# Two-layer transformer trunk with top-k masked attention, layer norms and embedding gates

A Trainium2 kernel in Tile, and a series of changes to it. Each change is traced through the code, then its result is given.

The kernel keeps 512 tokens transposed in SBUF as sixteen 128-row blocks, held in `F`, and splits the operands of its large products into a high and a low float32r part so that `mm3` forms a product from three matmuls. Weights stream through the three-slot `raw` and `wh`/`wl` tags, and `Ahead` prepares two items in advance while ScalarE and VectorE do the splitting. TensorE follows the order in which the code is traced, and the eight PSUM banks are eight single-slot tags. Small VectorE and ScalarE jobs wait as pieces in the queue `bg`, from which `pumped` takes one at a fixed interval of matmul steps. Tile derives the semaphores from the traced reads and writes and lets a new tile of a tag wait until the old one is released.

## The inputs

The reference program's inputs, by name, type and shape:

~~~text
x: float32 [1, 512, 2048]
p: float32 [2, 1, 512, 256]
positions: int32 [1, 512]
w_in_a: float32 [1, 2048, 6224]
w_o_a: float32 [1, 2048, 2048]
w_kv_b: float32 [2048, 1024]
w_in_b: float32 [1, 2048, 4096]
w_o_b: float32 [1, 2048, 2048]
ln_g: float32 [2, 2048]
ln_b: float32 [2, 2048]
w_ple: float32 [2, 256, 2048]
w_ple_gate: float32 [2, 2048, 2048]
~~~

## The kernel

This version passes the check below. Parts that the changes do not touch are left out, as marked.

~~~python
import math
from collections import deque
from contextlib import ExitStack
import concourse.bass as bass
import concourse.tile as tile
from concourse import mybir
from concourse._compat import with_exitstack
from concourse.masks import make_identity
F32 = mybir.dt.float32
F32R = mybir.dt.float32r
I32 = mybir.dt.int32
AF = mybir.ActivationFunctionType
ALU = mybir.AluOpType
PSUM = bass.MemoryType.PSUM
DRAM = bass.MemoryType.DRAM
T = 512
H = T // 2
D = 2048
NK = D // 128
NSEL = 128
ALPHA = 4.0 ** 0.25
HSCALE = 128.0 ** -0.5
FILL = -3.0e38
GONE = -3.4e38
MASK = -1.0e30
C_Q, C_K, C_V, C_G, C_IQ, C_IK = 0, 2048, 2560, 3072, 5120, 6144
HALF_SWAP_16 = [i ^ 16 for i in range(32)]
HALF_SWAP_8 = [i ^ 8 if i < 16 else i for i in range(32)]
def _split_bits(value, bits):
    m, e = math.frexp(value)
    return math.ldexp(math.floor(m * (1 << bits)), e - bits)
TWO_PI_PARTS = []
# ... lines 33 to 37 left out
def run(gen):
    for _ in gen:
        pass
def steps(gen, n):
    for _ in range(n):
        next(gen, None)
def interleave(main, n_main, fill, n_fill, lead=0):
    steps(fill, lead)
    done = 0
    for i, _ in enumerate(main, 1):
        steps(fill, n_fill * i // n_main - done)
        done = n_fill * i // n_main
    run(fill)
def merge(*gens):
    gens = list(gens)
    while gens:
        for g in list(gens):
            if next(g, gens) is gens:
                gens.remove(g)
            else:
                yield
# ... lines 59 to 75 left out
):
# ... lines 77 to 80 left out
        def __init__(self, engine):
            self.engine_ = engine
        def __getattr__(self, name):
            method = getattr(self.engine_, name)
            if not callable(method):
                return method
            def call(*args, **kw):
                ins = method(*args, **kw)
                if pinned[0]:
                    tc.keep_in_program_order(ins)
                return ins
            return call
    act, dve, pool = (Paced(e) for e in (nc.scalar, nc.vector, nc.gpsimd))
    pool = nc.gpsimd
    top = ctx.enter_context(tc.tile_pool(name="top", bufs=1))
    dram = ctx.enter_context(tc.tile_pool(name="dram", bufs=1, space=DRAM))
    psum = ctx.enter_context(tc.tile_pool(name="psum", bufs=1, space=PSUM))
    ctx.enter_context(tc.manual_schedule(engines={nc.tensor.engine}))
    def bank(i, name="ps"):
        return psum.tile([128, 512], F32, name=name, tag=f"bank{i}")
    def split(hi, lo, src, eng=dve):
        act.activation(hi, src, AF.Copy)
        eng.tensor_tensor(lo, src, hi.bitcast(F32), ALU.subtract)
    def mm3(out, a, b, start, stop):
        pe.matmul(out, a[0], b[0], start=start, stop=False)
        pe.matmul(out, a[0], b[1], start=False, stop=False)
        pe.matmul(out, a[1], b[0], start=False, stop=stop)
    ident = top.tile([128, 128], F32, name="ident")
    make_identity(nc, ident)
    lnc = top.tile([128, 2, 2, NK], F32, name="lnc")
    neg = top.tile([128, 128], F32R, name="neg")
    tri = top.tile([128, 128], F32R, name="tri")
    XH = [top.tile([128, T], F32R, name=f"xh{k}") for k in range(NK)]
    XL = [top.tile([128, T], F32R, name=f"xl{k}") for k in range(NK)]
    F = [top.tile([128, 4, T], F32, name=f"f{c}") for c in range(4)]
    def fblock(n):
        return F[n // 4][:, n % 4]
    zeros = XL[15][:, :128]
    dve.memset(fblock(0)[:, :128], 0.0)
    dve.tensor_copy(zeros, fblock(0)[:, :128])
    spun = bank(7, "spun")
    for _ in range(11):
        pe.matmul(spun[:, :128], zeros, zeros, start=True, stop=True)
    def plain(kb):
        return XH[kb], XL[kb]
    units = []
    def add_job(src, c0, n=512, nk=NK, strassen=False):
        if n <= 128:
            units.extend((src.rearrange("(k p) n -> p k n", p=128)[:, k : k + 8, c0 : c0 + n],) for k in (0, 8))
            return
        step = nk // 2
        for k in range(step):
            a, b = (k, k + step) if strassen else (2 * k, 2 * k + 1)
            units.append((src, a, b, c0, n))
    raws = deque()
    halves = []
    sent = [0]
    def next_raw():
        while sent[0] < len(units) and len(raws) < 3:
            raw = top.tile([128, 2, 512], F32, name="raw", tag="raw", bufs=3)
            unit = units[sent[0]]
            if len(unit) == 1:
                _, k, n = unit[0].shape
            else:
                k, n = 2, unit[-1]
            raw = raw.rearrange("p a n -> p (a n)")[:, : k * n].rearrange("p (k n) -> p k n", k=k)
            if len(unit) == 1:
                nc.sync.dma_start(raw, unit[0])
            else:
                src, a, b, c0, n = unit
                rows = src.rearrange("(k p) n -> p k n", p=128)
                step = b - a
                if sent[0] < 2:
                    for i, cut in enumerate(((0, H if sent[0] else NSEL, T), (0, T))):
                        for lo, hi in zip(cut, cut[1:]):
                            halves.append((raw[:, i, lo:hi], rows[:, a + i * step, c0 + lo : c0 + hi]))
                    if len(halves) == 6:
                        for n in (1, 3, 4, 2, 5, 0):
                            nc.sync.dma_start(*halves[n])
                else:
                    nc.sync.dma_start(raw, rows[:, a : b + 1 : step, c0 : c0 + n])
            raws.append(raw)
            sent[0] += 1
        return raws.popleft()
    class Ahead:
        def __init__(self, items, n):
            self.items, self.n, self.waiting = items, n, deque()
        def prime(self):
            while len(self.waiting) < self.n:
                it = next(self.items, None)
                if it is None:
                    break
                self.waiting.append(it)
            return self
        def __next__(self):
            self.prime()
            it = next(self.items, None)
            if it is not None:
                self.waiting.append(it)
            return self.waiting.popleft()
    def weight_parts():
        return tuple(top.tile([128, 512], F32R, name=n, tag=n, bufs=3) for n in ("wh", "wl"))
    def plain_items(jobs):
        for n, nk in jobs:
            if n <= 128:
                for k in range(0, nk, 4):
# ... lines 187 to 190 left out
                    split(*four, raw[:, k % 8 : k % 8 + 4])
                    yield from zip(*([w[:, a] for a in range(4)] for w in four))
                continue
            for _ in range(nk // 2):
                raw = next_raw()
                for a in range(2):
                    wh, wl = weight_parts()
                    split(wh[:, :n], wl[:, :n], raw[:, a])
                    yield wh, wl
    def first_items():
        for k2 in range(NK // 2):
            x = next_raw()
            if k2:
                for a in range(2):
                    split(*plain(2 * k2 + a), x[:, a])
            if k2 == 2:
                for small, src in ((posi, pos.broadcast_to([128, T])), (rc, rope_c), (lnc, ln_c)):
                    tc.keep_in_program_order(nc.sync.dma_start(small, src))
            for c in range(2):
                raw = next_raw()
                if k2 == 0 and c:
                    split(*(part[:, :NSEL] for part in plain(0)), x[:, 0, :NSEL])
                for a in range(2):
                    wh, wl = weight_parts()
                    if k2 == c == 0:
                        cuts = ((NSEL, T), (0, H), (H, T)) if a == 0 else ((0, T),) * 2
                        for n, (lo, hi) in enumerate(cuts):
                            parts, src = (plain(a), x) if n == 0 else ((wh, wl), raw)
                            hp, lp = (part[:, lo:hi] for part in parts)
                            if n == 0:
                                dve.tensor_copy(hp, src[:, a, lo:hi])
                            else:
                                act.activation(hp, src[:, a, lo:hi], AF.Copy)
                            dve.tensor_tensor(lp, src[:, a, lo:hi], hp.bitcast(F32), ALU.subtract)
                    else:
                        split(wh, wl, raw[:, a])
                    yield wh, wl
    def plain_stream(*jobs):
        return Ahead(plain_items(jobs), 2)
    def gemm_w(items, get, banks, n=512, order=range(NK)):
        for i, kb in enumerate(order):
            wh, wl = next(items)
            x = get(kb)
            for j, out in enumerate(banks):
                a, b = j * 128, min(n, (j + 1) * 128)
                mm3(out[: b - a], (wh[:, a:b], wl[:, a:b]), x, i == 0, i == len(order) - 1)
                yield
    PAIRED = [(c, k) for k in range(4) for c in (0, 1)] + [(c, k) for c in (0, 1) for k in range(4, 8)]
    def gemm_two(items, get, two):
        for c, k2 in PAIRED:
            for kb in (2 * k2, 2 * k2 + 1):
                wh, wl = next(items)
                for j, out in enumerate(two[c]):
                    a, b = j * 128, (j + 1) * 128
                    mm3(out, (wh[:, a:b], wl[:, a:b]), get(kb), kb == 0, kb == NK - 1)
                    yield
    def gemm_x(items, get, banks):
        for kb in range(NK):
            w = next(items)
            xh, xl = get(kb)
            for t, out in enumerate(banks):
                s = slice(t * 128, (t + 1) * 128)
                mm3(out, (xh[:, s], xl[:, s]), w, kb == 0, kb == NK - 1)
                yield
    bg = deque()
    def paced(fn, *args):
        pinned[0] = True
        fn(*args)
        pinned[0] = False
    def one():
        paced(bg.popleft())
    def pumped(gen, every=1):
        for i, _ in enumerate(gen):
            if bg and i % every == 0:
                one()
            yield
    def drain():
        while bg:
            one()
    def strassen_items(widths, wp):
        units = [n for n in widths for _ in range(NK // 2)]
        def prepare(n):
            raw = next_raw()
            rows = n // 256
            q = raw.rearrange("p a (b n) -> p (a b) n", b=2)
            two = [q[:, i].rearrange("p (j c) -> p j c", j=rows) for i in range(4)]
            st = wp.tile([128, 4 * H], F32, name="st", tag="st", bufs=2)[:, : 2 * n]
            st = st.rearrange("p (j i c) -> p j i c", j=rows, i=4)
            dve.tensor_tensor(st[:, :, 0], two[0], two[2], ALU.add)
            dve.tensor_tensor(st[:, :, 2], two[1], two[0], ALU.subtract)
            return q, two, st
        ready = prepare(units[0])
        for u, n in enumerate(units, 1):
            q, two, st = ready
            s1, s2, s3, s4 = (st[:, :, i] for i in range(4))
            dve.tensor_tensor(s2, s1, two[1], ALU.subtract)
            dve.tensor_tensor(s4, two[3], s2, ALU.subtract)
            rows = n // 256
            for j in range(rows):
                wh = top.tile([128, 512], F32R, name="wh", tag="wh", bufs=3)
                wl = top.tile([128, 512], F32R, name="wl", tag="wl", bufs=3)
                sh = wp.tile([128, 4, 128], F32R, name="sh", tag="sh", bufs=3)
                sl = wp.tile([128, 4, 128], F32R, name="sl", tag="sl", bufs=3)
                qh, ql = (w.rearrange("p (b c) -> p b c", b=4)[:, 0:3] for w in (wh, wl))
                split(qh, ql, q[:, 1:4, j * 128 : (j + 1) * 128])
                split(sh, sl, st[:, j])
                if j == rows - 1 and u < len(units):
                    ready = prepare(units[u])
                yield [(qh[:, i], ql[:, i]) for i in range(3)] + [(sh[:, i], sl[:, i]) for i in range(4)]
    def strassen_stream(widths, wp):
        return Ahead(strassen_items(widths, wp), 2)
    def product_banks(first):
        return [bank((first + i) % 8, f"m{i}").rearrange("p (j t) -> p j t", j=2) for i in range(7)]
    def gemm_s(items, C3, M):
        rows = M[0].shape[1]
        for k in range(NK // 2):
            b11, t1 = ((XH[k][:, s], XL[k][:, s]) for s in (slice(0, H), slice(H, T)))
            b21, b22 = ((XH[k + 8][:, s], XL[k + 8][:, s]) for s in (slice(0, H), slice(H, T)))
            t2, t3, t4 = ((C3[k][0][:, i], C3[k][1][:, i]) for i in range(3))
            for j in range(rows):
                pinned[0] = k == j == 0
                a11, a22, a12, s1, s2, s3, s4 = next(items)
                pinned[0] = False
                terms = ((a11, b11), (a12, b21), (s2, t2), (s3, t3), (s1, t1), (s4, b22), (a22, t4))
                for i, (a, b) in enumerate(terms):
                    first, final = (j == 0, j == 1) if rows == 2 else (i % 2 == 0, i % 2 == 1 or i == 6)
                    mm3(M[i][:, j], a, b, k == 0 and first, k == NK // 2 - 1 and final)
                    yield
    def quarter(x, i, j0=0, rows=2):
        j = j0 + rows * (i % 2 == 0)
        t = H * (i in (1, 2))
        return x[:, j : j + rows, t : t + H]
    def combine(wp, M, dst):
        m1, m2, m6, m7, m5, m3, m4 = M
        u = wp.tile([128, 2, H], F32, name="u", tag="u", bufs=1)[:, : m1.shape[1]]
        c11, c22, c12, c21 = (dst(i) for i in range(4))
        pinned[0] = True
        act.activation(u, m1, AF.Copy)
        act.activation(c21, m7, AF.Copy)
        act.activation(c12, m5, AF.Copy)
        dve.tensor_tensor(c11, m2, u, ALU.add)
        dve.tensor_tensor(u, m6, u, ALU.add)
        pinned[0] = False
        def onto(c):
            dve.tensor_tensor(c, c, u, ALU.add)
        def rest():
            dve.tensor_tensor(c22, c12, c21, ALU.add)
            dve.tensor_tensor(c12, m3, c12, ALU.add)
            dve.tensor_tensor(c21, c21, m4, ALU.subtract)
        paced(rest)
        return [lambda c=c: onto(c) for c in (c12, c21, c22)]
    def build_plain(k):
        for n in (k, k + 8):
            split(*plain(n), fblock(n))
    def stream_sums(k, tf, t1, C3):
        x0, x1 = fblock(k), fblock(k + 8)
        b21, b22 = x1[:, 0:H], x1[:, H:T]
        def sums():
            dve.tensor_tensor(t1, x0[:, H:T], x0[:, 0:H], ALU.subtract)
            dve.tensor_tensor(tf[:, 1], b22, x0[:, H:T], ALU.subtract)
            dve.tensor_tensor(tf[:, 0], b22, t1, ALU.subtract)
            dve.tensor_tensor(tf[:, 2], tf[:, 0], b21, ALU.subtract)
        return [sums, lambda: split(*C3[k], tf)]
    def turn_first(k, t1):
        split(XH[k][:, H:T], XL[k][:, H:T], t1)
    def first_chunk(gemm, TF, T1, C3, stream):
# ... lines 357 to 374 left out
    def c3_tiles(wp, ks):
        return [tuple(wp.tile([128, 3, H], F32R, name=f"c3{s}{k}") for s in "hl") for k in ks]
    PAIRS = [n for k in range(8) for n in (k, k + 8)]
# ... lines 378 to 387 left out
    PARTS = [512, 512, 512, 256, 256]
    LAST_PARTS = [512, 512, 512, 256, 128, 128]
    def add_parts(src, parts, first=0):
        for i, n in enumerate(parts):
            if i >= first:
                add_job(src, sum(parts[:i]), n)
    def add_finish(layer, w_o):
        add_parts(w_o, PARTS)
        add_job(pT[layer], 0, nk=2)
        for c in range(4):
            add_job(w_ple[layer], c * 512, nk=2)
        units.extend((w_ple_gate[layer], 2 * k, 2 * k + 1, c * 512, 512) for c, k in PAIRED)
        add_parts(w_ple_gate[layer], LAST_PARTS if layer else PARTS, 2)
# ... lines 401 to 405 left out
    x2 = dram.tile([D, T], F32, name="x2")
# ... lines 407 to 415 left out
    def rope_tables(wk, Ct, St, inv, sgn, posf):
        ang = wk.tile([128, T], F32, name="ang", tag="ang", bufs=2)
        kk = wk.tile([128, T], F32, name="kk", tag="kk", bufs=2)
# ... lines 419 to 438 left out
    spin = [0]
    def spare(name, first=4):
        spin[0] = (spin[0] + 1) % 3
        return bank(first + spin[0], name)
    def mm_banks(name):
        return [bank(j, name) for j in range(4)]
    ss = tc.tile_pool
    pa_ = ExitStack()
    pa = pa_.enter_context(ss(name="pa", bufs=1))
    am = [pa.tile([128, 128 * (i + 1)], F32, name=f"am{i}") for i in range(4)]
    pq_ = ExitStack()
    pq = pq_.enter_context(ss(name="pq", bufs=1))
    Cq = pq.tile([128, T], F32, name="Cq")
    Sq = pq.tile([128, T], F32, name="Sq")
    def all_items():
        yield from first_items()
        yield from plain_items([(80, NK), *[(512, NK)] * 10])
    items = Ahead(all_items(), 2)
    pi_ = ExitStack()
    ip = pi_.enter_context(ss(name="pi", bufs=1, side="right"))
    Ci = ip.tile([128, T], F32, name="Ci")
    Si = ip.tile([128, T], F32, name="Si")
    B1 = ip.tile([128, T], F32R, name="B1")
    B2 = ip.tile([128, T], F32R, name="B2")
    iws = ip.tile([128, 3, 16], F32, name="iws")
    stacks = {}
    rc = ip.tile([128, 4], F32, name="rc")
    posi = ip.tile([128, T], I32, name="posi")
    posf = ip.tile([128, T], F32, name="posf")
    LATE = T - NSEL
    late = slice(NSEL, T)
    def index_piece(c, j, rw):
        sa = ip.tile([128, LATE], F32R, name=f"sa{c}{j}")
        sb = ip.tile([128, LATE], F32R, name=f"sb{c}{j}")
        stacks[8 * c + 2 * j], stacks[8 * c + 2 * j + 1] = sa, sb
        def turn():
            sw = ip.tile([128, LATE], F32, name="isw", tag="isw", bufs=2)
            dve.stream_shuffle(sw, rw, HALF_SWAP_8)
            dve.tensor_tensor(sw, sw, Si[:, late], ALU.mult)
            dve.tensor_tensor(rw, rw, Ci[:, late], ALU.mult)
            dve.tensor_tensor(rw, rw, sw, ALU.add)
        def stack():
            act.activation(sa[0:64], rw[0:64], AF.Copy)
            act.activation(sb[64:128], rw[64:128], AF.Copy)
            dve.tensor_tensor(sa[64:128], rw[0:64], sa[0:64].bitcast(F32), ALU.subtract)
            dve.tensor_tensor(sb[0:64], rw[64:128], sb[64:128].bitcast(F32), ALU.subtract)
        bg.extend((turn, stack))
    def index_chunk(c, banks):
        for j in range(4):
            rw = ip.tile([128, LATE], F32, name="irw", tag="irw", bufs=4)
            act.activation(rw, banks[j], AF.Copy)
            index_piece(c, j, rw)
    def signs():
        trf = ip.tile([128, 128], F32, name="trf")
        pool.memset(trf, -1.0)
        dve.tensor_copy(neg, trf)
        pool.affine_select(out=trf, in_=trf, pattern=[[-1, 128]], compare_op=ALU.is_ge, fill=0.0, base=0, channel_multiplier=1)
        dve.tensor_copy(tri, trf)
    def late_plain(kb):
        return tuple(x[:, late] for x in plain(kb))
    def late_banks(where):
        return [bank(b, "iq")[:, :LATE] for b in where]
    def first_pair(banks):
        for k2 in range(NK // 2):
            for outs, get in zip(banks, (late_plain, plain)):
                for kb in (2 * k2, 2 * k2 + 1):
                    wh, wl = next(items)
                    for j, out in enumerate(outs):
                        s = slice(j * 128, (j + 1) * 128)
                        mm3(out, (wh[:, s], wl[:, s]), get(kb), kb == 0, kb == NK - 1)
                        yield
    bg.append(signs)
    bg.append(lambda: dve.tensor_copy(posf, posi))
    for table in ((Ci, Si, rc[:, 0:1], rc[:, 1:2]), (Cq, Sq, rc[:, 2:3], rc[:, 3:4])):
        bg.extend(rope_tables(ip, *table, posf))
    banks = late_banks((4, 5, 6, 7))
    kbanks = mm_banks("k")
    gemm = first_pair((banks, kbanks))
    steps(gemm, 32)
    gemm = pumped(gemm, 2)
    steps(gemm, NK * 8 - 32 - 8)
    index_chunk(0, banks)
    run(gemm)
    KF = [pq.tile([128, T], F32, name="kf", tag="kf", bufs=4) for g in range(4)]
    for g in range(4):
        act.activation(KF[g], kbanks[g], AF.Copy)
    ps = bank(4, "ik")
    run(pumped(gemm_w(items, plain, [ps], 80)))
    drain()
    ik = ip.tile([128, T], F32, name="ik")
    iksw = ip.tile([128, T], F32, name="iksw")
    pool.memset(ik[64:128], 0.0)
    act.activation(ik[0:80], ps[0:80], AF.Copy)
    dve.stream_shuffle(iksw[0:32], ik[0:32], HALF_SWAP_8)
    dve.tensor_tensor(iksw[0:32], iksw[0:32], Si[0:32], ALU.mult)
    dve.tensor_tensor(ik[0:32], ik[0:32], Ci[0:32], ALU.mult)
    dve.tensor_tensor(ik[0:32], ik[0:32], iksw[0:32], ALU.add)
    act.activation(B1[0:64], ik[0:64], AF.Copy)
    act.activation(B2[64:128], ik[0:64], AF.Copy)
    dve.tensor_tensor(B1[64:128], ik[0:64], B1[0:64].bitcast(F32), ALU.subtract)
    dve.tensor_tensor(B2[0:64], ik[0:64], B1[0:64].bitcast(F32), ALU.subtract)
    banks = late_banks(range(4))
    gemm = gemm_w(items, late_plain, banks)
    steps(gemm, 24)
    pt = bank(5, "iwt")
    for i in range(1, 4):
        pe.transpose(pt[:, (i - 1) * 128 : i * 128], ik[:, i * 128 : (i + 1) * 128], ident)
    for i in range(1, 4):
        o = (i - 1) * 128 + 64
        dve.tensor_scalar(iws[:, i - 1], pt[:, o : o + 16], 1.0 / 32.0, None, ALU.mult)
    run(gemm)
    index_chunk(1, banks)
    def index_scores():
        for i in range(1, 4):
            w = 128 * (i + 1)
            for h in range(16):
# ... lines 555 to 558 left out
                rl = ip.tile([128, T], F32, name="rl", tag="rl", bufs=3)
                act.activation(rl[:, :w], ps[:, :w], AF.Relu)
                wcol = iws[:, i - 1, h : h + 1]
                if h == 0:
                    dve.tensor_scalar(am[i], rl[:, :w], wcol, None, ALU.mult)
                else:
                    dve.scalar_tensor_tensor(am[i], rl[:, :w], wcol, am[i], ALU.mult, ALU.add)
                yield
            diag = am[i][:, i * 128 : w]
            pool.affine_select(out=diag, in_=diag, pattern=[[-1, 128]], compare_op=ALU.is_ge, fill=FILL, base=0, channel_multiplier=1)
        pool.memset(am[0], 0.0)
        pool.affine_select(out=am[0], in_=am[0], pattern=[[-1, 128]], compare_op=ALU.is_ge, fill=MASK, base=0, channel_multiplier=1)
    banks = [bank(b, "v") for b in (4, 5, 6, 7)]
    interleave(index_scores(), 48, pumped(gemm_x(items, plain, banks)), 40, lead=22)
# ... lines 573 to 576 left out
    K = [tuple(pkv.tile([128, T], F32R, name=f"k{s}{g}") for s in "hl") for g in range(4)]
    V = [tuple(pkv.tile([128, 512], F32R, name=f"v{s}{t}") for s in "hl") for t in range(4)]
    def split_queries(g):
        Q = []
        for h in range(4):
            q = tuple(pkv.tile([128, T], F32R, name=f"q{s}", tag=f"q{s}", bufs=4) for s in "hl")
            split(*q, F[g][:, h])
            Q.append(q)
        return Q
    def rope(x):
        sw = pq.tile([128, T], F32, name="sw", tag="sw", bufs=1)
        r, s = x[0:32], sw[0:32]
        dve.stream_shuffle(s, r, HALF_SWAP_16)
        dve.tensor_tensor(s, s, Sq[0:32], ALU.mult)
        dve.tensor_tensor(r, r, Cq[0:32], ALU.mult)
        dve.tensor_tensor(r, r, s, ALU.add)
    for g in range(4):
        bg.append(lambda g=g: rope(KF[g]))
        bg.append(lambda g=g: split(*K[g], KF[g]))
    def topk(i):
        w = 128 * (i + 1)
        wk = pq.tile([128, T], F32, name="wk", tag="wk", bufs=1)[:, :w]
        m8 = pq.tile([128, 8], F32, name="m8", tag="m8", bufs=2)
        def first():
            dve.max(m8, am[i])
            dve.match_replace(wk, m8, am[i], GONE)
        def more():
            dve.max(m8, wk)
            dve.match_replace(wk, m8, wk, GONE)
        def mask():
            dve.tensor_tensor(am[i], wk, am[i], ALU.is_equal)
            dve.tensor_scalar(am[i], am[i], MASK, None, ALU.mult)
        return [first] + [more] * (NSEL // 8 - 1) + [mask]
    for i in range(1, 4):
        bg.append(lambda i=i: bg.extendleft(reversed(topk(i))))
    for t in range(4):
        split(*V[t], banks[t])
    for g in range(4):
        banks = [bank(b + 4 * (g % 2), "q") for b in range(4)]
        run(pumped(gemm_w(items, plain, banks), 3))
        for h in range(4):
            act.activation(F[g][:, h], banks[h], AF.Copy)
            if g < 3:
                bg.append(lambda g=g, h=h: rope(F[g][:, h]))
    drain()
    Q = split_queries(0)
    for h in range(4):
        rope(F[3][:, h])
    pq_.close()
    pb_ = ExitStack()
    pb = pb_.enter_context(ss(name="pb", bufs=1))
    def attend(g, Q):
        d = slice(g * 128, (g + 1) * 128)
        P = {}
        def scores(i):
            w = 128 * (i + 1)
            s = slice(i * 128, w)
            sm = pb.tile([128, 4, 4], F32, name="sm", tag="sm", bufs=2)
            P[i] = pb.tile([128, 4, 384 + 128 * (i % 2)], F32, name="p", tag=f"p{i % 2}")
            for h in range(4):
                ps = spare("s")
                mm3(ps[:, :w], [q[:, s] for q in Q[h]], [k[:, :w] for k in K[g]], True, True)
                p = P[i][:, h, :w]
                mx, nm, rs, ri = (sm[:, h, j : j + 1] for j in range(4))
                dve.tensor_tensor_reduce(p, ps[:, :w], am[i], 1.0, GONE, ALU.add, ALU.max, mx)
                dve.tensor_scalar(nm, mx, -HSCALE, None, ALU.mult)
                act.activation(p, p, AF.Exp, bias=nm, scale=HSCALE, accum_out=rs)
                dve.reciprocal(ri, rs)
                dve.tensor_scalar(p, p, ri, None, ALU.mult)
                yield
        def apply(i):
            po = bank(7, "o")
            ready = []
            def values(kb, parts):
                mm3(po, [v[:, d] for v in V[kb]], parts, kb == 0, kb == i)
            for kb in range(i + 1):
                pt = spare("pt")
                for h in range(4):
                    pe.transpose(pt[:, h * 128 : (h + 1) * 128], P[i][:, h, kb * 128 : (kb + 1) * 128], ident)
                parts = tuple(pb.tile([128, 512], F32R, name=f"p{x}", tag=f"p{x}", bufs=2) for x in "hl")
                split(*parts, pt)
                yield
                if ready:
                    values(*ready.pop())
                    yield
                ready.append((kb, parts))
            values(*ready.pop())
            act.activation(F[g][:, :, i * 128 : (i + 1) * 128], po.rearrange("p (h q) -> p h q", h=4), AF.Copy)
            yield
        yield from scores(0)
        for i in range(4):
            yield from merge(*([scores(i + 1)] if i < 3 else []), apply(i))
    for g in range(4):
        banks = mm_banks("g")
        interleave(attend(g, Q), 36, gemm_w(items, plain, banks), 50 - 6 * (g == 0), lead=8 + 6 * (g == 0))
        if g < 3:
            Q = split_queries(g + 1)
        for h in range(4):
            sg = pb.tile([128, T], F32, name="sg", tag="sg", bufs=2)
            act.activation(sg, banks[h], AF.Silu)
            dve.tensor_tensor(F[g][:, h], F[g][:, h], sg, ALU.mult)
    pb_.close()
    pkv_.close()
    pa_.close()
    def finish_layer(layer, resid, last, keep, early, ahead):
        def chunk_rows(src, c):
            return src[c * 512 : (c + 1) * 512, :].rearrange("(j p) t -> p j t", p=128)
        E8 = [
            kept.enter_context(tc.tile_pool(name=f"e{i}{layer}", bufs=1, side="right")).tile([128, 4, T], F32, name=f"E{i}")
            for i, kept in enumerate(keep)
        ]
        fp_ = ExitStack()
        fp = fp_.enter_context(tc.tile_pool(name=f"fp{layer}", bufs=1, side="right"))
        E = [E8[n // 4][:, n % 4] for n in range(8)] + [fp.tile([128, T], F32, name=f"e{n}") for n in range(8, NK)]
        S = fp.tile([128, T], F32, name="S")
        rs = fp.tile([128, T], F32, name="rs")
        lp_ = ExitStack()
        lp = lp_.enter_context(tc.tile_pool(name=f"ln{layer}", bufs=1, side="right"))
        Qs, cen = (lp.tile([128, T], F32, name=n) for n in ("Qs", "cen"))
        def parts_of(src):
            parts = tuple(lp.tile([128, T], F32R, name=n, tag=n, bufs=2) for n in ("th", "tl"))
            split(*parts, src)
            return parts
        def total(parts, b, between):
            h, l = parts
            ps = bank(b, "sum")
            pe.matmul(ps, neg, h, start=True, stop=False)
            steps(between, 1)
            pe.matmul(ps, neg, l, start=False, stop=True)
            return ps
        def square(n):
            if n == 0:
                act.activation(Qs, fblock(n), AF.Square)
                return
            sq = lp.tile([128, T], F32, name="sq", tag="sq", bufs=2)
            act.activation(sq, fblock(n), AF.Square)
            dve.tensor_tensor(Qs, Qs, sq, ALU.add)
        def moments(n):
            dve.tensor_tensor(S, S, fblock(n), ALU.add)
            square(n)
        def centre(n):
            dve.tensor_tensor(fblock(n), fblock(n), cen, ALU.subtract)
            square(n)
        def centre_block(n):
            dve.tensor_tensor(fblock(n), fblock(n), dm, ALU.subtract)
        def centred_residual(n):
            y = fblock(n)
            dve.scalar_tensor_tensor(y, y, ALPHA, cen, ALU.mult, ALU.subtract)
        def onto(n, b):
            dve.tensor_tensor(fblock(n), fblock(n), b, ALU.add)
# ... lines 727 to 738 left out
        def first_onto(j, b):
            y = F[0][:, j]
            dve.scalar_tensor_tensor(y, y, ALPHA, b, ALU.mult, ALU.add)
        def sum_first(j):
            if j == 1:
                dve.tensor_tensor(S, F[0][:, 0], F[0][:, 1], ALU.add)
            elif j:
                dve.tensor_tensor(S, S, F[0][:, j], ALU.add)
# ... lines 747 to 749 left out
        def gemm_part(stream, c, n, where, every):
            banks = [bank(b, f"o{c}") for b in where]
            return banks, pumped(gemm_w(stream, plain, banks, n), every)
# ... lines 753 to 775 left out
        PT = []
        for a in range(2):
            h, l = (lp.tile([128, T], F32R, name=f"pt{x}{a}") for x in "hl")
# ... lines 779 to 792 left out
        def embed(c, where):
            banks = [bank(b, "pe") for b in where]
            yield from gemm_w(pitems, PT.__getitem__, banks, order=range(2))
            for j in range(4):
                act.activation(E[4 * c + j], banks[j], AF.Copy)
# ... lines 798 to 806 left out
        dve.scalar_tensor_tensor(va, qps, -1.0 / D, va, ALU.mult, ALU.subtract)
        dve.tensor_scalar(va, va, 1.0e-5, None, ALU.add)
        act.activation(rs, va, AF.Abs_reciprocal_sqrt)
        run(second)
        centre_block(0)
        dve.tensor_tensor(sd, rs, rs, ALU.mult)
        dve.scalar_tensor_tensor(sd, sd, -0.5, va, ALU.mult, ALU.mult)
        dve.scalar_tensor_tensor(rs, sd, 1.5, rs, ALU.add, ALU.mult)
        run(embed(2, (6, 7, 0, 1)))
        fourth = embed(3, (2, 3, 4, 5))
        steps(fourth, 4)
        parts = LAST_PARTS if layer else PARTS
        gitems = plain_stream(*[(n, NK) for n in parts]).prime()
        def normalise(n):
            y = fblock(n)
            if n:
                centre_block(n)
            dve.tensor_tensor(y, y, rs, ALU.mult)
            affine = dict(bias=lnc[:, 1, layer, n : n + 1], scale=lnc[:, 0, layer, n : n + 1])
            hi, lo = plain(n)
            act.activation(hi, y, AF.Identity, **affine)
            act.activation(y, y, AF.Identity, **affine)
            dve.tensor_tensor(lo, y, hi.bitcast(F32), ALU.subtract)
        normalise(0)
        run(fourth)
        two = [[bank(b, f"g{c}") for b in where] for c, where in enumerate(((6, 7, 0, 1), (2, 3, 4, 5)))]
        gemm = gemm_two(gitems, plain, two)
        for k in range(1, NK):
            paced(normalise, k)
            steps(gemm, 5 if k > 1 else 4)
        steps(gemm, 22)
        lp_.close()
        tc.keep_in_program_order(nc.scalar.preload_act_table_set("sigmoid_and_others"))
        early = early(E8)
        with tc.tile_pool(name=f"pe{layer}", bufs=1, side="right") as ep:
            def gated(n, b, t=slice(0, T)):
                sg = ep.tile([128, T], F32, name="sg", tag="sg", bufs=4)[:, t]
                act.activation(sg, b[:, t], AF.Sigmoid)
                dve.tensor_tensor(sg, sg, E[n][:, t], ALU.mult)
                dve.tensor_tensor(fblock(n)[:, t], fblock(n)[:, t], sg, ALU.add)
            def store(n, k, t=slice(0, T)):
                rows = last[n * 128 : (n + k) * 128, t].rearrange("(j p) t -> p j t", p=128)
                nc.sync.dma_start(rows, F[n // 4][:, n % 4 : n % 4 + k, t])
            def close(n, b):
                for t in (slice(0, H), slice(H, T)):
                    gated(n, b, t)
                    store(n, 1, t)
            first = 0
            banks = two[0]
            plan = list(zip(parts[1:], ((2, 3, 4, 5), (6, 7, 0, 1), (4, 5), (6, 7)))) + [(0, ())]
            if layer:
                plan[3:] = [(128, (0,)), (128, (1,)), (0, ())]
            for c, (n, where) in enumerate(plan):
                for j, b in enumerate(banks):
                    if len(banks) == 1:
# ... lines 862 to 888 left out
    def first_sums(E8):
        shared.extend(E8)
        C3.extend(c3_tiles(ps_.enter_context(tc.tile_pool(name="sp0", bufs=1)), range(4)))
        flat, first = (e.rearrange("p n t -> p (n t)") for e in E8)
        TF.extend(flat[:, n : n + 3 * H].rearrange("p (i t) -> p i t", i=3) for n in (0, 2 * T))
        T1.extend(first[:, n * H : (n + 1) * H] for n in range(8))
        return [piece for k in range(4) for piece in stream_sums(k, TF[k % 2], T1[k], C3)]
    def first_blocks(gemm):
        for k in range(2):
            paced(build_plain, k)
            steps(gemm, 5)
        kitems.prime()
    pk_, pv_ = ExitStack(), ExitStack()
    finish_layer(0, xT, x2, (pk_, pv_), first_sums, first_blocks)
    with ps_:
        sp = ps_.enter_context(tc.tile_pool(name="sp1", bufs=1))
# ... lines 905 to 911 left out
        def turn_values(t):
            s = slice(t * 128, (t + 1) * 128)
            ps = bank(2, "vt")
            for g in range(4):
                pe.transpose(ps[:, g * 128 : (g + 1) * 128], Vf[:, g, s], ident)
            act.activation(Vf[:, :, s], ps.rearrange("p (g d) -> p g d", g=4), AF.Copy)
        for n, dst in enumerate((Vf, *F)):
            M = product_banks(4 - n)
# ... lines 920 to 930 left out
    pc = pc_.enter_context(tc.tile_pool(name="pc", bufs=1))
    K, Q = {}, {}
    V = [tuple(pc.tile([128, 4, 128], F32R, name=f"v{s}{t}") for s in "hl") for t in range(4)]
    def split_keys(g):
        K[g] = tuple(pc.tile([128, T], F32R, name=f"k{s}", tag=f"k{s}", bufs=2) for s in "hl")
        split(*K[g], Kf[:, g])
    def split_values(t):
        split(*V[t], Vf[:, :, t * 128 : (t + 1) * 128])
    def split_scaled(g, i):
        qh, ql = (pc.tile([128, 4, 128], F32R, name=f"q{s}", tag=f"q{s}", bufs=4) for s in "hl")
        src = F[g][:, :, i * 128 : (i + 1) * 128]
        act.activation(qh, src, AF.Copy, scale=HSCALE)
        dve.scalar_tensor_tensor(ql, src, HSCALE, qh.bitcast(F32), ALU.mult, ALU.subtract)
        Q[i] = tuple(a.rearrange("p h q -> p (h q)") for a in (qh, ql))
    def restore(raw, k):
        split(XH[k][:, H:T], XL[k][:, H:T], raw[:, k % 4])
    def gate_items():
        for k, n in ((0, 6), (4, 2)):
            yield from plain_items([(512, n)])
            raw = next_raw()
            bg.extend(lambda raw=raw, k=k: restore(raw, k) for k in range(k, k + 4))
        yield from plain_items([(512, 8), *[(512, NK)] * 3])
    items = Ahead(gate_items(), 2)
    def gate_first(banks):
        for kb in (*range(8, NK), *range(8)):
            wh, wl = next(items)
            for j, out in enumerate(banks):
                s = slice(j * 128, (j + 1) * 128)
                mm3(out, (wh[:, s], wl[:, s]), plain(kb), kb == 8, kb == 7)
                yield
# ... lines 961 to 970 left out
    def work():
        return px.tile([128, 512], F32, name="wk", tag="wk", bufs=4)
    def strict(ap):
        v = ap.rearrange("p (h q) -> p h q", h=4)
        pool.affine_select(out=v, in_=v, pattern=[[0, 4], [1, 128]], compare_op=ALU.is_gt, fill=0.0, base=0, channel_multiplier=-1)
    def sticks(g, Q):
# ... lines 977 to 981 left out
        def logits(u):
# ... lines 983 to 988 left out
            sp = px.tile([128, 512], F32, name="run", tag="run", bufs=2) if keep else work()
# ... lines 990 to 995 left out
            parts = tuple(px.tile([128, 512], F32R, name=f"s{s}", tag=f"s{s}", bufs=4) for s in "hl")
# ... lines 997 to 1002 left out
            elif kb:
                below = tuple(px.tile([128, 512], F32R, name=f"r{s}", tag=f"s{s}", bufs=4) for s in "hl")
# ... lines 1005 to 1008 left out
        def weights(u):
# ... lines 1010 to 1018 left out
            parts = tuple(px.tile([128, 512], F32R, name=f"a{s}", tag=f"a{s}", bufs=2) for s in "hl")
            split(*parts, a)
            state[u] = parts
        def values(u):
            i, kb = units[u]
            if kb == i:
                out[i] = bank(7, "o")
            mm3(out[i], [v[:, g] for v in V[kb]], state.pop(u), kb == i, kb == 0)
            if kb == 0:
                act.activation(F[g][:, :, i * 128 : (i + 1) * 128], out[i].rearrange("p (h q) -> p h q", h=4), AF.Copy)
# ... lines 1029 to 1036 left out
    for g in range(4):
# ... lines 1038 to 1047 left out
        for h in range(4):
            sg = work()
            act.activation(sg, banks[h], AF.Silu)
            dve.tensor_tensor(F[g][:, h], F[g][:, h], sg, ALU.mult)
    px_.close()
    pk_.close()
# ... lines 1054 to 1056 left out
def kernel(x, p, positions, w_in_a, w_o_a, w_kv_b, w_in_b, w_o_b, ln_g, ln_b, w_ple, w_ple_gate):
    import numpy as np
    import concourse.bacc as _bacc
    from concourse.bass_utils import run_bass_kernel_spmd as _run
    def inverse_frequencies(half):
        j = np.arange(half, dtype=np.float32) / np.float32(half)
        return (np.float32(1.0) / (np.float32(500000.0) ** j)).astype(np.float32)
    rope = np.zeros((128, 4), np.float32)
    fi, fq = inverse_frequencies(8), inverse_frequencies(16)
    for base in (0, 64):
        for j in range(8):
            rope[base + j, 0:2] = fi[j], -1.0
            rope[base + 8 + j, 0:2] = fi[j], 1.0
    for j in range(16):
        rope[j, 2:4] = fq[j], -1.0
        rope[16 + j, 2:4] = fq[j], 1.0
    lay = np.ascontiguousarray
    ln = np.stack([np.asarray(ln_g), np.asarray(ln_b)]).reshape(2, 2, NK, 128)
    ins = {
        "xT": lay(np.asarray(x)[0].T),
        "pT": lay(np.asarray(p)[:, 0].transpose(0, 2, 1)),
        "pos": lay(np.asarray(positions)),
        "rope_c": rope,
        "ln_c": lay(ln.transpose(3, 0, 1, 2)),
        "w_in_a": lay(np.asarray(w_in_a)[0]),
        "w_o_a": lay(np.asarray(w_o_a)[0]),
# ... lines 1083 to 1089 left out
    args = [
        nc.dram_tensor(n, a.shape, mybir.dt.from_np(a.dtype), kind="ExternalInput").ap() for n, a in ins.items()
    ]
    args.append(nc.dram_tensor("out_0_dram", (D, T), F32, kind="ExternalOutput").ap())
    with tile.TileContext(nc, schedule_with_timeline_sim=True) as tc:
        trunk_kernel(tc, *args)
    r = _run(nc, [ins], core_ids=[0])
    return lay(np.asarray(r.results[0]["out_0_dram"]).T)[None]
~~~

## The check

Each version is built for the chip and then run in the instruction-level simulator with its race detector on. The run must end, and the outputs must be finite and agree with the reference within bounds. A version can fail by a data race (a PSUM bank conflict among them), a semaphore race, a deadlock, NaN or inf, wrong values, a read of memory that it has not written, or a refusal by the build. The simulator fills memory that was never written with NaN and refuses most reads of bytes that still belong to an earlier tile. Tile gives a tile its slot at its first write; tiles of one tag take their slots in the order in which the code first writes them, while other ready work may be reordered; a deadlock over slots is found when the kernel is built.

## Change 1, to the kernel above

~~~diff
--- before.py
+++ after.py
@@ -204,8 +204,12 @@
                 for a in range(2):
                     split(*plain(2 * k2 + a), x[:, a])
             if k2 == 2:
-                for small, src in ((posi, pos.broadcast_to([128, T])), (rc, rope_c), (lnc, ln_c)):
-                    tc.keep_in_program_order(nc.sync.dma_start(small, src))
+                tc.keep_in_program_order(nc.sync.dma_start(rc, rope_c))
+            if k2 in (2, 3):
+                half = slice(64 * (k2 - 2), 64 * (k2 - 1))
+                tc.keep_in_program_order(nc.sync.dma_start(posi[half], pos.broadcast_to([64, T])))
+            if k2 == NK // 2 - 1:
+                tc.keep_in_program_order(nc.sync.dma_start(lnc, ln_c))
             for c in range(2):
                 raw = next_raw()
                 if k2 == 0 and c:
@@ -307,6 +311,8 @@
             b11, t1 = ((XH[k][:, s], XL[k][:, s]) for s in (slice(0, H), slice(H, T)))
             b21, b22 = ((XH[k + 8][:, s], XL[k + 8][:, s]) for s in (slice(0, H), slice(H, T)))
             t2, t3, t4 = ((C3[k][0][:, i], C3[k][1][:, i]) for i in range(3))
+            sides = (b11, b21, t2, t3, t1, b22, t4)
+            terms = []
             for j in range(rows):
                 pinned[0] = k == j == 0
                 a11, a22, a12, s1, s2, s3, s4 = next(items)
~~~

The change loads `rc` first, splits the `posi` load into two half-partition DMAs in successive `k2` rounds, moves the `lnc` load to the last round, and binds `sides` and an empty `terms` in `gemm_s`. Two things are to be checked: whether `mm3` in `gemm_s` still receives the current row's pairs, and whether both halves of `posi` are written before the `bg` piece copies them into `posf`.

Inside the `j` loop the line `terms = ((a11, b11), (a12, b21), ...` still rebinds `terms` before `enumerate(terms)` reads it. The empty list and `sides` are never used, so `mm3` receives the current row's pairs.

`Ahead` with n = 2 has produced m + 2 items once call m of `next(items)` returns. `first_items` yields four items per `k2` round, so round 2 opens with item 9, in call 7, and round 3 with item 13, in call 11. `first_pair` makes one call per four steps: call 7 falls in step 25 and call 11 in step 41. The DMA into `posi[0:64]` is thus traced in step 25 and the one into `posi[64:128]` in step 41.

After `steps(gemm, 32)`, `pumped(gemm, 2)` pops a piece at steps 33, 35 and so on. The first is `signs`, the second `dve.tensor_copy(posf, posi)`. The copy is traced at step 35 over all 128 partitions, and Tile makes the later DMA wait for it. Rows 64 to 127 are read before anything has written them.

Verdict: it reads memory that it has not written, or goes out of bounds.

Result: the version read memory that it had not written, or went out of bounds.

~~~text
RuntimeError: Attempt to read data for sbuf tensor posi_145 (id: 58) accessed memory that's partially uninitialized
~~~

## Change 2, to the kernel above

~~~diff
--- before.py
+++ after.py
@@ -119,8 +119,8 @@
     dve.memset(fblock(0)[:, :128], 0.0)
     dve.tensor_copy(zeros, fblock(0)[:, :128])
     spun = bank(7, "spun")
-    for _ in range(11):
-        pe.matmul(spun[:, :128], zeros, zeros, start=True, stop=True)
+    for _ in range(6):
+        pe.matmul(spun.rearrange("p (a n) -> p a n", a=4), zeros, zeros.unsqueeze(1).broadcast_to([128, 4, 128]), start=True, stop=True)
     def plain(kb):
         return XH[kb], XL[kb]
     units = []
@@ -204,8 +204,12 @@
                 for a in range(2):
                     split(*plain(2 * k2 + a), x[:, a])
             if k2 == 2:
-                for small, src in ((posi, pos.broadcast_to([128, T])), (rc, rope_c), (lnc, ln_c)):
-                    tc.keep_in_program_order(nc.sync.dma_start(small, src))
+                tc.keep_in_program_order(nc.sync.dma_start(rc, rope_c))
+            if k2 in (2, 3):
+                half = slice(64 * (k2 - 2), 64 * (k2 - 1))
+                tc.keep_in_program_order(nc.sync.dma_start(posi[half], pos.broadcast_to([64, T])))
+            if k2 == NK // 2 - 1:
+                tc.keep_in_program_order(nc.sync.dma_start(lnc, ln_c))
             for c in range(2):
                 raw = next_raw()
                 if k2 == 0 and c:
@@ -463,7 +467,7 @@
     iws = ip.tile([128, 3, 16], F32, name="iws")
     stacks = {}
     rc = ip.tile([128, 4], F32, name="rc")
-    posi = ip.tile([128, T], I32, name="posi")
+    posi = Si.bitcast(I32)
     posf = ip.tile([128, T], F32, name="posf")
     LATE = T - NSEL
     late = slice(NSEL, T)
@@ -514,9 +518,9 @@
     banks = late_banks((4, 5, 6, 7))
     kbanks = mm_banks("k")
     gemm = first_pair((banks, kbanks))
-    steps(gemm, 32)
+    steps(gemm, 48)
     gemm = pumped(gemm, 2)
-    steps(gemm, NK * 8 - 32 - 8)
+    steps(gemm, NK * 8 - 48 - 8)
     index_chunk(0, banks)
     run(gemm)
     KF = [pq.tile([128, T], F32, name="kf", tag="kf", bufs=4) for g in range(4)]
~~~

The change replaces the warm-up matmuls with six wider ones, splits and reorders the small loads, places `posi` in the bytes of `Si`, and starts pumping `bg` after 48 steps. Two things are to be checked: whether both halves of `posi` are loaded before the copy into `posf` is traced, and whether `rope_tables` writes `Si` only after `posf` holds the positions.

`Ahead` with n = 2 has produced m + 2 items once call m of `next(items)` returns, and each `k2` round yields four. Round 2 opens with item 9 in call 7, round 3 with item 13 in call 11. At four steps per call the two halves of `posi` are traced in steps 25 and 41. Pumping starts after 48 steps, so `signs` is popped at step 49 and `dve.tensor_copy(posf, posi)` at step 51. Both DMAs stand before the copy, and Tile makes the copy wait for them. 48 + 72 is 120 steps, where the last product into the late banks has been issued, so `index_chunk(0, banks)` still reads finished sums.

`posi` and `Si` are the same 2 KiB per partition, as int32 and as float32. The copy is the second entry of `bg`; the pieces that `bg.extend(rope_tables(...))` adds stand behind it, and `popleft` keeps that order. A piece that fills `Si` is traced after the copy and waits for its read. `turn`, which reads `Si`, is appended later still.

Verdict: it passes the check.

Result: the version passed the check.

## Change 3, on top of change 2

~~~diff
--- before.py
+++ after.py
@@ -311,14 +311,22 @@
             b11, t1 = ((XH[k][:, s], XL[k][:, s]) for s in (slice(0, H), slice(H, T)))
             b21, b22 = ((XH[k + 8][:, s], XL[k + 8][:, s]) for s in (slice(0, H), slice(H, T)))
             t2, t3, t4 = ((C3[k][0][:, i], C3[k][1][:, i]) for i in range(3))
+            sides = (b11, b21, t2, t3, t1, b22, t4)
+            terms = []
             for j in range(rows):
                 pinned[0] = k == j == 0
                 a11, a22, a12, s1, s2, s3, s4 = next(items)
                 pinned[0] = False
-                terms = ((a11, b11), (a12, b21), (s2, t2), (s3, t3), (s1, t1), (s4, b22), (a22, t4))
-                for i, (a, b) in enumerate(terms):
-                    first, final = (j == 0, j == 1) if rows == 2 else (i % 2 == 0, i % 2 == 1 or i == 6)
-                    mm3(M[i][:, j], a, b, k == 0 and first, k == NK // 2 - 1 and final)
+                terms.append((a11, a12, s2, s3, s1, s4, a22))
+                if k:
+                    order = [(i, j) for i in range(7)]
+                elif j == rows - 1:
+                    order = [(i, n) for some in (range(3), range(3, 7)) for n in range(rows) for i in some]
+                else:
+                    continue
+                for i, n in order:
+                    first, final = (n == 0, n == 1) if rows == 2 else (i % 2 == 0, i % 2 == 1 or i == 6)
+                    mm3(M[i][:, n], terms[n][i], sides[i], k == 0 and first, k == NK // 2 - 1 and final)
                     yield
     def quarter(x, i, j0=0, rows=2):
         j = j0 + rows * (i % 2 == 0)
@@ -524,8 +532,10 @@
     index_chunk(0, banks)
     run(gemm)
     KF = [pq.tile([128, T], F32, name="kf", tag="kf", bufs=4) for g in range(4)]
+    KP = pq.tile([128, T], F32, name="rp", tag="rp", bufs=1)
     for g in range(4):
         act.activation(KF[g], kbanks[g], AF.Copy)
+        act.activation(KP[32 * g : 32 * g + 32], KF[g][0:32], AF.Copy)
     ps = bank(4, "ik")
     run(pumped(gemm_w(items, plain, [ps], 80)))
     drain()
@@ -587,15 +597,18 @@
             split(*q, F[g][:, h])
             Q.append(q)
         return Q
-    def rope(x):
+    def rope(heads, packed):
         sw = pq.tile([128, T], F32, name="sw", tag="sw", bufs=1)
-        r, s = x[0:32], sw[0:32]
-        dve.stream_shuffle(s, r, HALF_SWAP_16)
-        dve.tensor_tensor(s, s, Sq[0:32], ALU.mult)
-        dve.tensor_tensor(r, r, Cq[0:32], ALU.mult)
-        dve.tensor_tensor(r, r, s, ALU.add)
+        def turn():
+            dve.stream_shuffle(sw, packed, HALF_SWAP_16)
+            dve.tensor_tensor(sw, sw, Sq, ALU.mult)
+            dve.tensor_tensor(packed, packed, Cq, ALU.mult)
+        def back(h):
+            rows = slice(32 * h, 32 * h + 32)
+            dve.tensor_tensor(heads[h][0:32], packed[rows], sw[rows], ALU.add)
+        return [turn] + [lambda h=h: back(h) for h in range(4)]
+    bg.extend(rope(KF, KP))
     for g in range(4):
-        bg.append(lambda g=g: rope(KF[g]))
         bg.append(lambda g=g: split(*K[g], KF[g]))
     def topk(i):
         w = 128 * (i + 1)
@@ -618,14 +631,17 @@
     for g in range(4):
         banks = [bank(b + 4 * (g % 2), "q") for b in range(4)]
         run(pumped(gemm_w(items, plain, banks), 3))
+        packed = pq.tile([128, T], F32, name="rp", tag="rp", bufs=1)
         for h in range(4):
             act.activation(F[g][:, h], banks[h], AF.Copy)
-            if g < 3:
-                bg.append(lambda g=g, h=h: rope(F[g][:, h]))
+            act.activation(packed[32 * h : 32 * h + 32], F[g][0:32, h], AF.Copy)
+        pieces = rope([F[g][:, h] for h in range(4)], packed)
+        if g < 3:
+            bg.extend(pieces)
     drain()
     Q = split_queries(0)
-    for h in range(4):
-        rope(F[3][:, h])
+    for piece in pieces:
+        piece()
     pq_.close()
     pb_ = ExitStack()
     pb = pb_.enter_context(ss(name="pb", bufs=1))
@@ -669,14 +685,19 @@
             yield
         yield from scores(0)
         for i in range(4):
-            yield from merge(*([scores(i + 1)] if i < 3 else []), apply(i))
+            following = scores(i + 1) if i < 3 else iter(())
+            if i == 0:
+                for _ in range(2):
+                    next(following)
+                    yield
+            yield from merge(following, apply(i))
     for g in range(4):
         banks = mm_banks("g")
         interleave(attend(g, Q), 36, gemm_w(items, plain, banks), 50 - 6 * (g == 0), lead=8 + 6 * (g == 0))
         if g < 3:
             Q = split_queries(g + 1)
         for h in range(4):
-            sg = pb.tile([128, T], F32, name="sg", tag="sg", bufs=2)
+            sg = pb.tile([128, T], F32, name="sg", tag="sg", bufs=3)
             act.activation(sg, banks[h], AF.Silu)
             dve.tensor_tensor(F[g][:, h], F[g][:, h], sg, ALU.mult)
     pb_.close()
@@ -832,12 +853,15 @@
             act.activation(y, y, AF.Identity, **affine)
             dve.tensor_tensor(lo, y, hi.bitcast(F32), ALU.subtract)
         normalise(0)
+        steps(fourth, 2)
+        paced(normalise, 1)
         run(fourth)
         two = [[bank(b, f"g{c}") for b in where] for c, where in enumerate(((6, 7, 0, 1), (2, 3, 4, 5)))]
         gemm = gemm_two(gitems, plain, two)
-        for k in range(1, NK):
+        steps(gemm, 4)
+        for k in range(2, NK):
             paced(normalise, k)
-            steps(gemm, 5 if k > 1 else 4)
+            steps(gemm, 5)
         steps(gemm, 22)
         lp_.close()
         tc.keep_in_program_order(nc.scalar.preload_act_table_set("sigmoid_and_others"))
@@ -1071,9 +1095,10 @@
         for j in range(8):
             rope[base + j, 0:2] = fi[j], -1.0
             rope[base + 8 + j, 0:2] = fi[j], 1.0
-    for j in range(16):
-        rope[j, 2:4] = fq[j], -1.0
-        rope[16 + j, 2:4] = fq[j], 1.0
+    for base in range(0, 128, 32):
+        for j in range(16):
+            rope[base + j, 2:4] = fq[j], -1.0
+            rope[base + 16 + j, 2:4] = fq[j], 1.0
     lay = np.ascontiguousarray
     ln = np.stack([np.asarray(ln_g), np.asarray(ln_b)]).reshape(2, 2, NK, 128)
     ins = {
~~~

The change reorders the first round of `gemm_s`, packs four heads into one `rope`, runs two `scores` steps and `normalise(1)` earlier, and gives `sg` three buffers. Two things are to be checked: whether each `packed` tile can wait for the single `rp` slot until deferred pieces finish with the previous one, and whether each bank in `M` is opened once, before its other products.

Before the query loop `bg` receives 5 pieces of `rope(KF, KP)`, 4 splits and 3 top-k entries that each unfold into 17: 63 pops. A gemm of 64 steps pumped every third step pops 22, so `KP` is finished in round 0. After round 1, 24 remain, the last 5 working on round 0's `packed`, when round 1 writes its own. That write waits for the `rp` slot. Its last holder, `back(3)` of round 0, is round 3's second pop; its operands are round 0's `packed`, `sw` and `F[0]`, and being pinned it also stands behind `back(2)` and a weight split, neither of which needs round 1's `packed`. The `packed` writes are unpinned, so `F[g]` copies and weight splits pass them, the gemms proceed, and no circle closes. Round 3 pops the final 12.

In `gemm_s` with two rows, k = 0 issues i = 0 to 2 for n = 0 then n = 1, then i = 3 to 6 likewise. Row 1's call there splits a further item into row 0's `wh` slot before row 0's matmuls are traced; that split is unpinned and waits while those matmuls, which do not need it, run. `first` is `n == 0`, so each bank opens once. The Trainium skill's PSUM page says such a start clears the whole bank's bits, so (i, 1) overwrites its columns and later rounds add.

Verdict: it passes the check.

Result: the version passed the check.

## Change 4, on top of change 2

~~~diff
--- before.py
+++ after.py
@@ -467,7 +467,7 @@
     iws = ip.tile([128, 3, 16], F32, name="iws")
     stacks = {}
     rc = ip.tile([128, 4], F32, name="rc")
-    posi = Si.bitcast(I32)
+    posi = ip.tile([128, T], I32, name="posi")
     posf = ip.tile([128, T], F32, name="posf")
     LATE = T - NSEL
     late = slice(NSEL, T)
@@ -518,9 +518,9 @@
     banks = late_banks((4, 5, 6, 7))
     kbanks = mm_banks("k")
     gemm = first_pair((banks, kbanks))
-    steps(gemm, 48)
+    steps(gemm, 32)
     gemm = pumped(gemm, 2)
-    steps(gemm, NK * 8 - 48 - 8)
+    steps(gemm, NK * 8 - 32 - 8)
     index_chunk(0, banks)
     run(gemm)
     KF = [pq.tile([128, T], F32, name="kf", tag="kf", bufs=4) for g in range(4)]
~~~

The change gives `posi` its own tile again and starts pumping `bg` after 32 steps of `first_pair` instead of 48, while the `posi` load stays split over two `k2` rounds. Two things are to be checked: whether the pool `pi` has room for the separate `posi`, and whether both halves of `posi` are written before the copy into `posf` is traced.

`posi` takes 512 × 4 bytes, 2 KiB per partition, from `ip`. The other tiles requested from `top`, `pa`, `pq` and `pi` are those of the first printed kernel, whose `ip` also held a separate `posi`. The pool has the room.

The load is still split: `if k2 in (2, 3):` sends 64 partitions in each round. `Ahead` has produced m + 2 items once call m of `next(items)` returns, and a round yields four items. Round 2 opens with item 9, in call 7; round 3 opens with item 13, in call 11. `first_pair` calls once per four steps, which puts the DMA into rows 0 to 63 in step 25 and the DMA into rows 64 to 127 in step 41.

`pumped(gemm, 2)` now starts after step 32. It pops `signs` at step 33 and `dve.tensor_copy(posf, posi)` at step 35, six steps before the second DMA is traced. Tile takes that DMA as a later overwrite and holds it behind the copy. The copy reads all 128 partitions while the upper 64 have never been written.

Verdict: it reads memory that it has not written, or goes out of bounds.

Result: the version read memory that it had not written, or went out of bounds.

~~~text
RuntimeError: Attempt to read data for sbuf tensor posi_140 (id: 58) accessed memory that's partially uninitialized
~~~

## Change 5, on top of change 3

~~~diff
--- before.py
+++ after.py
@@ -697,7 +697,7 @@
         if g < 3:
             Q = split_queries(g + 1)
         for h in range(4):
-            sg = pb.tile([128, T], F32, name="sg", tag="sg", bufs=3)
+            sg = pb.tile([128, T], F32, name="sg", tag="sg", bufs=2)
             act.activation(sg, banks[h], AF.Silu)
             dve.tensor_tensor(F[g][:, h], F[g][:, h], sg, ALU.mult)
     pb_.close()
@@ -853,8 +853,6 @@
             act.activation(y, y, AF.Identity, **affine)
             dve.tensor_tensor(lo, y, hi.bitcast(F32), ALU.subtract)
         normalise(0)
-        steps(fourth, 2)
-        paced(normalise, 1)
         run(fourth)
         two = [[bank(b, f"g{c}") for b in where] for c, where in enumerate(((6, 7, 0, 1), (2, 3, 4, 5)))]
         gemm = gemm_two(gitems, plain, two)
~~~

The change returns `sg` in the attention gating to two buffers and removes the two steps of `fourth` and the paced `normalise(1)` before `run(fourth)`. Two things are to be checked: whether each `sg` slot is released in time for the head that takes it next, and whether every block is normalised once before `gemm_two` reads its `XH` and `XL`.

Four heads per `g` take `sg` from two slots. Head h + 2 writes its tile once `dve.tensor_tensor(F[g][:, h], F[g][:, h], sg, ALU.mult)` of head h has read the old one. That multiply is traced two heads earlier and needs only `F[g]` and its own `sg`, so every slot comes free.

The loop in the version it starts from is `for k in range(2, NK):`, and the diff leaves it so. With `paced(normalise, 1)` gone, the calls are `normalise(0)` and k = 2 to 15: fifteen calls for sixteen blocks. Nothing normalises block 1.

`steps(gemm, 4)` issues the products of kb = 0. The five steps after `normalise(2)` begin with four products of kb = 1, which read `XH[1]` and `XL[1]`. `first_items` and later splits have written those tiles, so the read is legal, but they hold an operand from before the norm. `fblock(1)` likewise misses its centring, `rs` and affine when `gated` adds to it. Every gate column sums over kb = 1, so the values are finite and wrong.

Verdict: it gives wrong values.

Result: the version gave wrong values.

~~~text
output 0 (1, 512, 2048): relative error 2.693e-01 (under 2e-2 is asked for); farthest at (0, 453, 140): 8.049345970153809 for 3.144742250442505
~~~

## Change 6, on top of change 3

~~~diff
--- before.py
+++ after.py
@@ -597,18 +597,15 @@
             split(*q, F[g][:, h])
             Q.append(q)
         return Q
-    def rope(heads, packed):
+    def rope(x):
         sw = pq.tile([128, T], F32, name="sw", tag="sw", bufs=1)
-        def turn():
-            dve.stream_shuffle(sw, packed, HALF_SWAP_16)
-            dve.tensor_tensor(sw, sw, Sq, ALU.mult)
-            dve.tensor_tensor(packed, packed, Cq, ALU.mult)
-        def back(h):
-            rows = slice(32 * h, 32 * h + 32)
-            dve.tensor_tensor(heads[h][0:32], packed[rows], sw[rows], ALU.add)
-        return [turn] + [lambda h=h: back(h) for h in range(4)]
-    bg.extend(rope(KF, KP))
+        r, s = x[0:32], sw[0:32]
+        dve.stream_shuffle(s, r, HALF_SWAP_16)
+        dve.tensor_tensor(s, s, Sq[0:32], ALU.mult)
+        dve.tensor_tensor(r, r, Cq[0:32], ALU.mult)
+        dve.tensor_tensor(r, r, s, ALU.add)
     for g in range(4):
+        bg.append(lambda g=g: rope(KF[g]))
         bg.append(lambda g=g: split(*K[g], KF[g]))
     def topk(i):
         w = 128 * (i + 1)
@@ -631,17 +628,14 @@
     for g in range(4):
         banks = [bank(b + 4 * (g % 2), "q") for b in range(4)]
         run(pumped(gemm_w(items, plain, banks), 3))
-        packed = pq.tile([128, T], F32, name="rp", tag="rp", bufs=1)
         for h in range(4):
             act.activation(F[g][:, h], banks[h], AF.Copy)
-            act.activation(packed[32 * h : 32 * h + 32], F[g][0:32, h], AF.Copy)
-        pieces = rope([F[g][:, h] for h in range(4)], packed)
-        if g < 3:
-            bg.extend(pieces)
+            if g < 3:
+                bg.append(lambda g=g, h=h: rope(F[g][:, h]))
     drain()
     Q = split_queries(0)
-    for piece in pieces:
-        piece()
+    for h in range(4):
+        rope(F[3][:, h])
     pq_.close()
     pb_ = ExitStack()
     pb = pb_.enter_context(ss(name="pb", bufs=1))
~~~

The change returns `rope` to one head at a time on rows 0 to 31 and drops the `packed` tiles, while the fill of `KP` and the repeated rope constants stay. Two things are to be checked: whether rows 0 to 31 of `Cq` and `Sq` hold the factors each head needs, and whether `KP`, filled but not read, leaves `KF` and the slots of `pq` intact.

With base = 0 the constant loop puts `fq[j], -1.0` in rows 0 to 15 and `fq[j], 1.0` in rows 16 to 31, and `Cq` and `Sq` are built from columns 2 and 3 of `rc`. `rope(x)` reads only `Cq[0:32]` and `Sq[0:32]`, and `HALF_SWAP_16` exchanges row j with row j ^ 16 inside those 32 rows. Each head has its rotary part there, so the factors match. The copies in rows 32 to 127 reach no head. Each K rope precedes its split in `bg`, `drain()` empties the ropes of `F[0]` to `F[2]` before `split_queries(0)`, and `F[3]` is turned before `pq_.close()`.

`act.activation(KP[32 * g : 32 * g + 32], KF[g][0:32], AF.Copy)` only reads `KF`. The in-place multiply on `KF[g]` is traced later and waits for that read. `KP` is now the only tile of tag `rp`, so no tile waits for its slot. `sw` has one slot: each call writes it first with the shuffle and reads it last in the same call's add, which frees it for the next call.

Verdict: it passes the check.

Result: the version passed the check.

## Change 7, on top of change 3

~~~diff
--- before.py
+++ after.py
@@ -317,16 +317,10 @@
                 pinned[0] = k == j == 0
                 a11, a22, a12, s1, s2, s3, s4 = next(items)
                 pinned[0] = False
-                terms.append((a11, a12, s2, s3, s1, s4, a22))
-                if k:
-                    order = [(i, j) for i in range(7)]
-                elif j == rows - 1:
-                    order = [(i, n) for some in (range(3), range(3, 7)) for n in range(rows) for i in some]
-                else:
-                    continue
-                for i, n in order:
-                    first, final = (n == 0, n == 1) if rows == 2 else (i % 2 == 0, i % 2 == 1 or i == 6)
-                    mm3(M[i][:, n], terms[n][i], sides[i], k == 0 and first, k == NK // 2 - 1 and final)
+                terms = ((a11, b11), (a12, b21), (s2, t2), (s3, t3), (s1, t1), (s4, b22), (a22, t4))
+                for i, (a, b) in enumerate(terms):
+                    first, final = (j == 0, j == 1) if rows == 2 else (i % 2 == 0, i % 2 == 1 or i == 6)
+                    mm3(M[i][:, j], a, b, k == 0 and first, k == NK // 2 - 1 and final)
                     yield
     def quarter(x, i, j0=0, rows=2):
         j = j0 + rows * (i % 2 == 0)
~~~

The change returns `gemm_s` to issuing each row's seven products as its item arrives, in every round, leaving the `sides` binding and the initial empty `terms` in place. Two things are to be checked: whether `terms` pairs every weight with its right operand when `mm3` reads it, and whether `first` clears each bank of `M` only before the first product written there.

Each turn of `j` unpacks seven operands from `next(items)` and then binds `terms` to a new tuple: `(a11, b11), (a12, b21), (s2, t2), (s3, t3), (s1, t1), (s4, b22), (a22, t4)`. This replaces the empty list before `enumerate(terms)` reads it, and `sides` has no reader. The seven weights stand beside the same right operands that `sides` lists in order. All seven products of an item are traced before the next call, so item m + 2, which `Ahead` splits in call m, takes a `wh` slot whose old readers, those of item m - 1, are already traced.

With two rows, `first` is `j == 0` and takes effect only at k = 0. Row 0 opens all seven banks, one per i, and row 1 follows without a start. By the Trainium skill's PSUM page the start clears the written-bits of the whole bank, so row 1's first product overwrites its 256 columns and the rest add. With one row the order is i = 0 to 6 with a start at each even i, the same sequence as in the version it starts from.

Verdict: it passes the check.

Result: the version passed the check.

## Change 8, on top of change 3

~~~diff
--- before.py
+++ after.py
@@ -685,12 +685,7 @@
             yield
         yield from scores(0)
         for i in range(4):
-            following = scores(i + 1) if i < 3 else iter(())
-            if i == 0:
-                for _ in range(2):
-                    next(following)
-                    yield
-            yield from merge(following, apply(i))
+            yield from merge(*([scores(i + 1)] if i < 3 else []), apply(i))
     for g in range(4):
         banks = mm_banks("g")
         interleave(attend(g, Q), 36, gemm_w(items, plain, banks), 50 - 6 * (g == 0), lead=8 + 6 * (g == 0))
~~~

The change removes the two `scores(1)` steps that `attend` took ahead of `apply(0)` and merges the two generators from their start again. Two things are to be checked: whether `attend` still yields the 36 steps that `interleave` is told to expect, and whether each tile in `P` and each bank from `spare` is fully read before its slot is taken again.

`scores(i)` yields once per head, 4 times for each of four i: 16. `apply(i)` yields once per kb, once more for each kb after the first, and once at the end, which is 2i + 2: 2, 4, 6 and 8, or 20 in all. `merge` yields once for each successful `next`. Together `attend` gives 36 steps, the number that `interleave` is told.

`P[i]` uses the tag p0 or p1 by the parity of i, one slot each. `P[2]` is first written in turn i = 1, after turn 0's `merge` has run `apply(0)`, with its transposes of `P[0]`, to the end. `P[3]` follows `apply(1)` in the same way. `scores(i)` has ended before `apply(i)` starts, so all four heads are written.

`spare` rotates over banks 4, 5 and 6. A score bank is read by `tensor_tensor_reduce` and a transpose bank by `split(*parts, pt)`, both before the step yields, so three requests later the old readers are already traced. Bank 7 belongs to one `apply` at a time, whose closing copy into `F[g]` empties it.

Verdict: it passes the check.

Result: the version passed the check.
